# A change to a kernel

A Trainium2 kernel in raw Bass. Each change is traced through the code before it is run; then its result is given, and at the end why.

## The inputs

From the reference program:

~~~python
D_MODEL = 1024
BATCH = 1
SEQ = 256
DEPTH = 2
HEAD_DIM = 64
NSA_HEADS = 4
DIFF_HEADS = 4
FOX_HEADS = 8
NSA_WIDTH = NSA_HEADS * HEAD_DIM
DIFF_WIDTH = DIFF_HEADS * HEAD_DIM
FOX_WIDTH = FOX_HEADS * HEAD_DIM
MIX_WIDTH = NSA_WIDTH + DIFF_WIDTH + FOX_WIDTH
NSA_KV_HEADS = 1
NSA_GROUP = NSA_HEADS // NSA_KV_HEADS
NSA_BRANCHES = 3
CMP_BLOCK = 32
CMP_STRIDE = 16
CMP_HIDDEN = 256
SLC_BLOCK = 64
SLC_TOPK = 16
WINDOW = 512
DIFF_QK_DIM = HEAD_DIM // 2
DIFF_V_DIM = HEAD_DIM
D_FF = 2752
PLE_DIM = 256
ROPE_THETA = 10000.0
QUERY_BLOCK = 128
SLC_QUERY_BLOCK = 32
LN_EPS = 1e-5
NEG_BIG = -1e30
DEEPNORM_ALPHA = (2.0 * DEPTH) ** 0.25
DEEPNORM_BETA = (8.0 * DEPTH) ** -0.25
IN_SPLITS = (
    NSA_WIDTH,
    6 * NSA_KV_HEADS * HEAD_DIM,
    NSA_BRANCHES * NSA_HEADS,
    2 * DIFF_HEADS * DIFF_QK_DIM,
    2 * DIFF_HEADS * DIFF_QK_DIM,
    DIFF_HEADS * DIFF_V_DIM,
    FOX_WIDTH, FOX_WIDTH, FOX_WIDTH,
    FOX_HEADS,
)
IN_COLS = sum(IN_SPLITS)
N_MOD = 9
def setup_inputs(seed=0):
    out = dict(first_inputs(seed))
    for name, value in second_inputs(seed + 1).items():
        if name != "x":
            out[name + "_2"] = value
    return out
def setup_inputs(seed=0):
    import zlib
    import numpy as np
    out = dict(_drawn_inputs(seed))
    spreads = {}
    factors = {'fox_b_f': 51.448,
     'nsa_pos_k': 200.0,
     'nsa_pos_v': 200.0,
     'nsa_phi_k1': 28.798,
     'nsa_phi_k2': 28.361,
     'diff_lambda': 5.678,
     'diff_subln_g': 176.418,
     'ple_b_gate': 22.853,
     'conv_pw1_b_2': 8.0,
     'conv_dw_b_2': 6.09,
     'conv_ln_g_2': 3.005,
     'conv_ln_b_2': 8.0,
     'conv_pw2_b_2': 5.129,
     'attn_sink_2': 8.0,
     'nsa_phi_v1': 3.256,
     'nsa_phi_v2': 2.95}
    for name, (base, spread) in spreads.items():
        noise = np.random.default_rng([zlib.crc32(name.encode()), seed]).standard_normal(out[name].shape)
        drawn = base * np.exp(spread * noise) if base else spread * noise
        out[name] = __import__('jax').numpy.asarray(drawn.astype(out[name].dtype))
    for name, factor in factors.items():
        out[name] = (out[name] * factor).astype(out[name].dtype)
    return out
~~~

## The kernel

This version passes the check below. Parts that the changes do not touch are left out, as marked.

~~~python
import math
from contextlib import ExitStack
import numpy as np
import concourse.bass as bass
from concourse import mybir
P = 128
D = 1024
KT = D // P
S = 256
ST = S // P
DEPTH = 2
FF = 2816
# ... lines 13 to 18 left out
GROUPS = 18
# ... lines 20 to 22 left out
NC = (S - CMP_BLOCK) // CMP_STRIDE + 1
# ... lines 24 to 29 left out
NMOD = 9
# ... lines 31 to 54 left out
def lay_constants(inp):
# ... lines 56 to 87 left out
    seen = (ends[None, None, :] <= np.arange(S).reshape(ST, P).T[:, :, None])
# ... lines 89 to 92 left out
    def cols(a):
# ... lines 94 to 117 left out
def stream():
# ... lines 119 to 128 left out
    fills = [("ada", l, g, 8, True) for l in range(DEPTH) for g in range(GROUPS)][::-1]
# ... lines 130 to 174 left out
def lay_weights(inp):
# ... lines 176 to 222 left out
    items = list(stream())
# ... lines 224 to 231 left out
    for kind, key, t, n, _ in items:
# ... lines 233 to 243 left out
        elif kind == "ada":
            parts = [once("ada", key, lambda: by_k(inp["ada_w_2"][key]))[:, :, t * Q:t * Q + Q].reshape(P, -1)]
        elif kind == "phi":
            parts = [np.concatenate([inp[m][key].reshape(CMP_BLOCK, 64, HID).transpose(1, 0, 2)
                                     for m in ("nsa_phi_k1", "nsa_phi_v1")], axis=0).reshape(P, -1)]
        elif kind == "phi2":
# ... lines 250 to 262 left out
class Seen:
    def __init__(self):
        self.at = {}
    def __call__(self, sem, n=1):
        self.at[sem.name] = self.at.get(sem.name, 0) + n
        return self.at[sem.name]
    def now(self, sem):
        return self.at.get(sem.name, 0)
def build(nc, weights, consts, x_in, ctx_in, p_in, out, n_quarters):
# ... lines 272 to 274 left out
    with ExitStack() as stack:
        def sb(name, shape, dt=F32):
            return stack.enter_context(nc.sbuf_tensor(name, shape, dt))
        def sem(name):
            return stack.enter_context(nc.semaphore(name))
        ps = stack.enter_context(nc.psum_tensor("ps", [P, 8, 512], F32))
# ... lines 281 to 286 left out
        zh = sb("zh", [P, KT, 512])
        zl = sb("zl", [P, KT, 512])
# ... lines 289 to 291 left out
        std = sb("std", [P, 512])
        row_buf = sb("row_buf", [P, Q])
        mods_raw = sb("mods_raw", [P, NMOD, KT, 2])
        mods = sb("mods", [P, NMOD, KT, 2])
# ... lines 296 to 303 left out
        sc = sb("sc", [P, ST, 4, PITCH])
# ... lines 305 to 311 left out
        gates = sb("gates", [P, ST, 12])
        lam_t = sb("lam_t", [P, 64])
        lam_s = sb("lam_s", [P, 4])
        subg = sb("subg", [P, 64])
        neg_max = sb("neg_max", [P, 32, 2])
# ... lines 317 to 322 stand in the diff
            n = int(np.prod(shape))
            names = " ".join("abcd"[:len(shape)])
# ... lines 325 to 328 left out
        val = carve(4608, ST, V_ALL)
        probs = carve(6400, 3, 512)
        probs_t = carve(7936, 2, 512)
        heads = carve(8960, ST, D)
# ... lines 333 to 335 left out
        pc_t = carve(7680, ST, P)
        tmp = gated
        square = hidden
        wide = hidden[:, KT:2 * KT, :]
# ... lines 340 to 345 left out
        def c(name, rows=slice(0, P)):
            s, w = place[name]
            return cst[rows, s:s + w]
        def r(ap):
            return ap.bitcast(F32R)
# ... lines 351 to 362 left out
        stat_ready = sem("stat_ready")
        y_ready = sem("y_ready")
        dev_ready = sem("dev_ready")
        sq_ready = sem("sq_ready")
# ... lines 367 to 372 stand in the diff
        dve_step = sem("dve_step")
        act_step = sem("act_step")
# ... lines 375 to 461 left out
        def fills_before(l, n):
            return GROUPS * l + 6 * n + (4 if (n, l) != (2, 1) else 6)
        def has_fill(n, l):
            return (n, l) not in ((0, 0), (2, 1))
# ... lines 466 to 471 left out
        def pieces(T):
            return [(k, h, cols) for k in range(KT) for h, cols in enumerate(halves(T))]
# ... lines 474 to 534 left out
        class PE:
            def __init__(self, pe):
# ... lines 537 to 539 left out
                self.fills = 0
                self.turns = 0
            def start(self):
                pass
            def split_x(self, T):
                pass
            def coming_input(self, T):
                return [self.seen(in_ready, T // S) for _ in range(KT)]
# ... lines 548 to 553 left out
            def z(self, k, cols):
                return zh[:, k, cols], zl[:, k, cols]
# ... lines 556 to 570 left out
            def group(self, outs, T, lap=None, coming=None):
                for a in range(2):
                    quarters = []
                    for i in range(4):
                        k = 4 * a + i
                        for n, (o, first) in enumerate(outs):
                            if i == 0:
                                quarters.append(self.quarter(lap))
                            if coming and n == 0:
                                self.pe.wait_ge(in_ready, coming[k])
# ... lines 581 to 590 left out
                return [(ps[:, j % 4, g * S:g * S + S], g == 0) for g in range(2)]
            def ffn(self, T, rms=False):
                pe = self.pe
# ... lines 594 to 602 stand in the diff
                            outs = self.gate_up(j, T) if j > 1 else self.gate_up(0, T) + self.gate_up(1, T)
                            self.group(outs, T, i, coming if j == 1 else None)
                self.q, self.split = q0 + 4 * FT, s0 + 4 * FT
# ... lines 606 to 635 left out
            def stat(self, T, bank, ready, src, k, pair):
                if not pair or k % 2 == 0:
                    self.pe.wait_ge(ready, self.seen(ready))
                m = self.mm(ps[:, bank, 0:T], c("mean"), src[:, k, 0:T], k == 0, k == KT - 1, skip_group_check=True)
                if k == KT - 1:
                    m.then_inc(stat_ready, 1)
            def follow(self, T, d, rms):
                if rms:
                    if d >= 2:
                        self.stat(T, 0, sq_ready, square, d - 2, False)
                elif d >= 3 and d % 2 == 1:
                    for k in (d - 3, d - 2):
                        self.stat(T, 0, z_ready, wide, k, True)
            def stats(self, T, bank, ready, per, src):
                for k in range(KT):
                    if k % 2 == 0:
                        self.pe.wait_ge(ready, self.seen(ready, per))
                    m = self.mm(ps[:, bank, 0:T], c("mean"), src[:, k, 0:T], k == 0, k == KT - 1)
                m.then_inc(stat_ready, 1)
            def turn_rows(self, bank):
                if self.turns == self.fills:
# ... lines 657 to 664 left out
            def fill(self, rows=4, cols=6):
                self.turn_rows(cols)
                if self.fills == 0:
                    self.pe.wait_ge(cs_ready, 1)
                for k in range(KT):
                    w = self.raw_quarter()
                    strip = slice(32 * (k % 4), 32 * (k % 4) + 32)
                    self.done(self.mm(ps[strip, rows, :], cs[:, k, :], w, k < 4, k >= 4))
                self.fills += 1
            def fills_out(self):
                if self.fills:
                    self.pe.wait_ge(rows_taken, self.fills)
                if self.turns:
                    self.pe.wait_ge(cols_taken, self.turns)
            def post_norm(self, scale, eps, g, b):
                for k in (6, 7):
                    self.stat(S, 0, z_ready, wide, k, True)
                self.fill(2, 3)
# ... lines 683 to 696 stand in the diff
            def ple(self, l):
                self.pe.wait_ge(rest_landed, 32)
                for k in range(2):
# ... lines 700 to 707 left out
                self.fills_out()
                self.group([(ps[:, d, 0:S], True) for d in range(4)], S, coming=coming)
                for d in range(4, KT):
                    self.pe.wait_ge(sig_ready, self.seen.now(sig_ready) + d - 3)
                    self.tile(ps[:, d % 4, S:512], S)
                self.seen(sig_ready, KT)
                if l == DEPTH - 1:
                    self.pe.wait_ge(res_ready, 4 * DEPTH)
                    self.fill()
            def mixer(self, l):
                pe, seen = self.pe, self.seen
                coming = self.coming_input(S)
                pr0 = seen.now(proj_ready)
                self.fills_out()
                for n in range(9):
# ... lines 723 to 727 left out
                    for d in range(2):
                        o = ps[:, n % 4, d * S:d * S + S]
                        if 2 * n + d != T_FORGET:
# ... lines 731 to 736 stand in the diff
                        for t in range(ST):
                            for k in range(KT):
                                m = self.mm(ps[:, 7, 12 * t:12 * t + 12], x[:, k, t * P:t * P + P], wk[k][:, 32:44], k == 0, k == KT - 1)
                                if t == ST - 1 and k == KT - 2:
                                    self.done(m)
                        self.done(m)
                for n in range(3):
                    pe.wait_ge(proj_ready, pr0 + 9 + n - 3)
                    self.values(ps[:, (9 + n) % 4, :], range(ST))
                pe.wait_ge(val_ready, seen.now(val_ready) + 2)
                for a in range(2):
                    h, lo = self.quarter()
                    for t in range(ST):
# ... lines 750 to 756 left out
                self.fills_out()
# ... lines 758 to 786 left out
                for t in range(ST):
# ... lines 788 to 792 left out
                self.fill(0, 1)
                pe.wait_ge(cmp_probs, seen(cmp_probs))
                for t in range(ST):
                    m = nc.tensor.transpose(ps[:, 7, t * P:t * P + P], sc[:, t, :, :].rearrange("p a b -> p (a b)"), c("ident"))
                m.then_inc(cmp_turned, 1)
                self.fill(4, 3)
                pe.wait_ge(cmp_t, seen(cmp_t))
                for t in range(ST):
# ... lines 801 to 806 left out
                self.fills_out()
# ... lines 808 to 848 left out
            def jobs(self, n, maps, scores, blocks, v_of, kbs):
                pe, seen = self.pe, self.seen
                e0, p0, o0 = seen.now(exp_done), seen.now(probs_t_ready), seen.now(out_taken)
# ... lines 852 to 874 left out
            def turn_heads(self):
                pe, seen = self.pe, self.seen
                pe.wait_ge(heads_whole, seen(heads_whole))
                for t in range(ST):
# ... lines 879 to 882 left out
                pe.wait_ge(in_ready, seen(in_ready, 4))
# ... lines 884 to 887 left out
            def residual(self, T, g):
                pass
            def conv(self):
                pe, seen = self.pe, self.seen
                coming = self.coming_input(512)
                for n in range(KT):
                    if n >= 2:
                        pe.wait_ge(conv_taken, seen.now(conv_taken) + n - 1)
                    self.group([(ps[:, 2 * (n % 2) + g, :], True) for g in range(2)], 512, coming=coming if n == 0 else None)
                    for _ in range(CONV_FILLS[n]):
                        self.fill(6, 7)
                seen(conv_taken, KT)
                self.stats(512, 0, z_ready, 2, conv_out)
                self.fill(6, 7)
                self.stats(512, 1, sq_ready, 1, square)
                self.fill(6, 7)
                coming = self.coming_input(S)
                self.fills_out()
# ... lines 906 to 912 stand in the diff
                pe.wait_ge(in_ready, seen.now(in_ready))
# ... lines 914 to 921 stand in the diff
                        for i in range(2):
                            k = 2 * a + i
# ... lines 924 to 932 left out
                for _ in range(LATE_FILLS):
                    self.fill(6, 7)
                self.fills_out()
                pe.wait_ge(rope_ready, seen(rope_ready, 5))
                pe.wait_ge(qk_low, seen(qk_low, 6))
                def scores(first):
                    pair = (first, first + 1)
                    for n, (a, b) in enumerate(((zh, zh), (zl, zh), (zh, zl))):
# ... lines 941 to 956 left out
            def finish(self):
                for k in (6, 7):
                    self.stat(S, 0, sq_ready, square, k, False)
# ... lines 960 to 962 left out
        class Act:
            def __init__(self, act):
# ... lines 965 to 969 left out
                self.fills = 0
                self.taken = 0
            def f(self, out, in_, func, **kw):
                return nc.scalar.activation(out, in_, func, **kw)
# ... lines 974 to 986 left out
            def ahead(self, n=0):
                while self.s < self.q + n + AHEAD:
                    self.high()
# ... lines 990 to 993 left out
            def split_x(self, T):
                if self.q:
                    self.ahead()
                for k in range(KT):
# ... lines 998 to 1003 stand in the diff
                    self.act.wait_ge(cs_cleared, 1)
                    self.f(r(pick_r[:]), c("pick"), ACT.Copy)
                    for dst, src in ((ident_r, "ident"), (low_r, "low"), (high_r, "high")):
                        self.f(r(dst[:]), c(src), ACT.Copy).then_inc(masks_ready, 1)
                    self.f(cs[:, :, 0:2], c("csil").rearrange("p (k c) -> p k c", k=KT), ACT.Silu).then_inc(cs_ready, 1)
            def ffn(self, T, rms=False):
                act, seen = self.act, self.seen
                h0 = seen(hidden_ready, RING if seen.now(hidden_ready) == 0 else 0)
                self.ahead()
                self.take_rows()
# ... lines 1014 to 1035 left out
            def take_rows(self):
                if self.taken == self.fills:
                    return
                self.act.wait_ge(quarter_done, self.rows_at + RING)
                if self.taken:
                    self.act.wait_ge(rows_turned, self.taken)
                self.taken += 1
                self.f(row_buf[:], ps[:, self.rows_bank, :], ACT.Copy).then_inc(rows_taken, 1)
            def fill(self, rows=4, cols=6):
                self.take_rows()
# ... lines 1046 to 1076 stand in the diff
                    if (n, l) != (0, 0) or k % 2 == 0:
                        act.wait_ge(res_ready, seen(res_ready, T // S if (n, l) != (0, 0) else 1))
                    self.f(square[:, k, 0:T], x[:, k, 0:T], ACT.Square).then_inc(sq_ready, 1)
                if self.by_tile:
# ... lines 1081 to 1091 stand in the diff
                self.ahead()
            def ple(self, l):
                self.q += 4
                self.ahead()
                self.take_rows()
                for d in range(KT):
# ... lines 1098 to 1104 left out
                    self.f(square[:, d, 0:S], ps[:, d % 4, d // 4 * S:d // 4 * S + S], ACT.Sigmoid,
                           bias=c(f"ple_b{l}")[:, d:d + 1]).then_inc(sig_ready, 1)
                if l == DEPTH - 1:
                    self.fill()
            def mixer(self, l):
                act, seen = self.act, self.seen
                self.ahead(4)
                self.take_rows()
# ... lines 1113 to 1126 left out
                self.f(fl[:, 1, :], fl[:, 1, :], ACT.Ln, bias=c("eps", slice(0, 8))[:, 3:4]).then_inc(forget_act, 1)
# ... lines 1128 to 1131 left out
                for t in FOXES:
                    self.f(r(halves_at(zh, t, 2)), proj[:, t:t + 2, :], ACT.Copy).then_inc(qk_high, 1)
                self.used(2)
                for t in ROPED:
                    act.wait_ge(rope_ready, seen(rope_ready))
                    self.f(r(halves_at(zh, t, 2)), proj[:, t:t + 2, :], ACT.Copy).then_inc(qk_high, 1)
# ... lines 1138 to 1151 left out
                self.fill(0, 1)
                act.wait_ge(cmp_turned, seen(cmp_turned))
                self.f(pc_t.rearrange("p t q -> p (t q)"), ps[:, 7, 0:S], ACT.Copy).then_inc(cmp_t, 1)
                self.take_rows()
                self.fill(4, 3)
                self.ahead()
                self.take_rows()
                def exps(j, b):
                    t, maps, _, _ = JOBS[j]
                    for m in range(2):
                        self.f(probs[:, b, m * S:m * S + (t + 1) * P], ps[:, score_bank(j), m * S:m * S + (t + 1) * P], ACT.Exp,
                               bias=neg_max[:, j, m:m + 1], accum_out=sums[:, j, m:m + 1]).then_inc(exp_done, 1)
                self.jobs(len(JOBS), exps)
                act.wait_ge(rms_in, seen(rms_in))
                self.f(rms[:], rms[:], ACT.Sqrt, bias=c("eps")[:, 1:2], scale=1.0 / 64).then_inc(rms_act, 1)
# ... lines 1167 to 1174 left out
            def jobs(self, n, exps):
                act, seen = self.act, self.seen
                m0, t0 = seen.now(max_ready), seen.now(turned)
# ... lines 1178 to 1183 left out
            def turn_heads(self):
                act, seen = self.act, self.seen
                for t in range(ST):
                    for b in range(2):
# ... lines 1188 to 1193 stand in the diff
                act, seen = self.act, self.seen
                for n in range(KT):
                    self.ahead(4)
                    self.take_rows()
                    self.used(4)
                    if n >= 2:
                        act.wait_ge(conv_taken, seen.now(conv_taken) + n - 1)
                    self.f(gated[:, n % 2, :], ps[:, 2 * (n % 2) + 1, :], ACT.Sigmoid,
                           bias=c("pw1_b")[:, KT + n:KT + n + 1]).then_inc(sig_ready, 1)
                    for _ in range(CONV_FILLS[n]):
                        self.fill(6, 7)
                    if n == 0:
                        continue
                    act.wait_ge(conv_taken, seen.now(conv_taken) + n + 1)
                    w = c("conv_w").rearrange("p (k t) -> p k t", k=KT)
                    for t in range(SIDE):
# ... lines 1210 to 1212 left out
                        self.f(side[:, at % 4, :].rearrange("p (a s) -> p a s", a=2), conv_in[:, n, :, t:t + S], ACT.Copy,
                               scale=w[:, n, t:t + 1]).then_inc(side_product, 1)
                        if t < 4 and n < KT - 1:
# ... lines 1216 to 1221 stand in the diff
                self.take_rows()
                act.wait_ge(stat_ready, seen(stat_ready, 2))
                self.f(std[:], ps[:, 1, :], ACT.Sqrt, bias=c("eps")[:, 2:3]).then_inc(std_ready, 1)
                self.fill(6, 7)
                for k in range(KT):
                    act.wait_ge(scaled_ready, seen(scaled_ready))
# ... lines 1228 to 1233 stand in the diff
                act, seen = self.act, self.seen
                for n in range(5):
                    self.used(4)
# ... lines 1237 to 1245 left out
                for n in range(5):
                    act.wait_ge(rope_ready, seen(rope_ready))
                    if n < 4:
                        self.f(r(flat(zh)[:, 512 * n:512 * n + 512]), q_at[:, 2 * n:2 * n + 2, :].rearrange("p a b -> p (a b)"), ACT.Copy).then_inc(qk_high, 1)
                    else:
                        for d in range(2):
                            self.f(r(flat(zh)[:, 2048 + 512 * d:2560 + 512 * d]), k_at[:, d, :], ACT.Copy).then_inc(qk_high, 1)
                for _ in range(LATE_FILLS):
                    self.fill(6, 7)
                self.take_rows()
                self.ahead()
                def exps(j, b):
                    self.f(probs[:, b, :], ps[:, score_bank(j), :], ACT.Exp, bias=neg_max[:, j, 0:1], accum_out=sums[:, j, 0:1]).then_inc(exp_done, 1)
                    t, p, g, i = JOBS2[j]
                    h = 4 * (2 * p + i) + g
                    self.f(sink_e[:, j:j + 1], c("sink")[:, h:h + 1], ACT.Exp, bias=neg_max[:, j, 0:1]).then_inc(sink_ready, 1)
                self.jobs(len(JOBS2), exps)
                self.turn_heads()
# ... lines 1264 to 1269 stand in the diff
                act.wait_ge(stat_ready, seen(stat_ready))
                self.f(std[:, 0:S], ps[:, 0, 0:S], ACT.Sqrt, bias=c("eps")[:, 2:3]).then_inc(std_ready, 1)
        @block.scalar
        def _(act):
            stages(Act(act))
        class Dve:
            def __init__(self, dve):
# ... lines 1277 to 1281 left out
                self.fills = 0
                self.taken = 0
# ... lines 1284 to 1296 left out
            def low(self, lap=None):
# ... lines 1298 to 1303 left out
                self.tt(r(low[:, q % RING, :]), raw[:, q % RING, :], high[:, q % RING, :], ALU.subtract).then_inc(low_ready, 1)
            def ahead(self, n=0):
                while self.s < self.q + n + AHEAD:
                    self.low()
# ... lines 1308 to 1311 left out
            def tt(self, out, a, b, op):
                return nc.vector.tensor_tensor(out, a, b, op)
            def stt(self, out, a, s, b, op0, op1):
                return nc.vector.scalar_tensor_tensor(out, a, s, b, op0, op1)
# ... lines 1316 to 1321 left out
            def lows(self, T, src):
                for k, h, cols in pieces(T):
                    self.dve.wait_ge(norm_ready, self.seen(norm_ready))
                    self.tt(r(zl[:, k, cols]), src[:, k, cols], zh[:, k, cols], ALU.subtract).then_inc(in_ready, 1)
            def ffn(self, T, rms=False):
# ... lines 1327 to 1329 left out
                s0, f0 = seen.now(silu_ready), seen.now(h_high)
                h = hidden[:].rearrange("p (i j) n -> p i j n", i=LOOPS)
                with v.Fori(0, LOOPS) as i:
                    for j in range(STEPS):
# ... lines 1334 to 1338 left out
                        if j in (7, 8):
                            v.wait_ge(h_high, i * 2 + (f0 + j - 6))
                            self.tt(r(h_split[:, j - 7, 1, 0:T]), hidden[:, j - 7, 0:T], h_split[:, j - 7, 0, 0:T], ALU.subtract).then_inc(h_low, 1)
# ... lines 1342 to 1344 left out
                for f in range(2, FT):
                    v.wait_ge(h_high, seen(h_high))
                    self.tt(r(h_split[:, f % 2, 1, 0:T]), hidden[:, f, 0:T], h_split[:, f % 2, 0, 0:T], ALU.subtract).then_inc(h_low, 1)
# ... lines 1348 to 1352 left out
            def y_wait(self, T, d):
                if self.by_tile:
                    self.used(2 if T == 512 else 4)
                elif d % 4 == 3:
# ... lines 1357 to 1359 left out
            def take_cols(self, bank):
                if self.taken == self.fills:
                    return
                g = self.taken % GROUPS
                self.taken += 1
                self.dve.wait_ge(rows_turned, self.taken)
                nc.vector.tensor_copy(mods_raw[:].rearrange("p a k c -> p (a k c)")[:, 8 * g:8 * g + 8], ps[:, bank, 0:8]).then_inc(cols_taken, 1)
                if g % 2 == 1:
                    self.dve.wait_ge(cols_taken, self.taken)
                    self.modulation((self.taken - 1) // GROUPS, g // 2)
            def fill(self, rows=4, cols=6):
# ... lines 1371 to 1376 stand in the diff
                if at % 3 == 1:
                    self.link(i)
                    gn = c(f"norm_g{l}")[:, at // 3 * KT:at // 3 * KT + KT].unsqueeze(2).broadcast_to([P, KT, 2])
                    i = self.stt(mod_a[:, at // 3], mods[:, at], 1.0, gn, ALU.add, ALU.mult)
                elif at in (2, 8):
                    self.link(i)
                    i = self.ts(mods[:, at], mods[:, at], 0.5, None, ALU.mult)
# ... lines 1384 to 1389 stand in the diff
                v.wait_ge(z_ready, seen(z_ready, 4))
                v.wait_ge(stat_ready, seen(stat_ready))
                for n in range(4):
                    self.tt(wide[:, 2 * n:2 * n + 2, 0:S], wide[:, 2 * n:2 * n + 2, 0:S],
                            ps[:, 0, 0:S].unsqueeze(1).broadcast_to([P, 2, S]), ALU.subtract).then_inc(dev_ready, 1)
                self.fill(2, 3)
                v.wait_ge(dev_ready, seen(dev_ready, 4))
                seen(stat_ready)
# ... lines 1398 to 1410 stand in the diff
            def pre_norm(self, T, n, l):
# ... lines 1412 to 1444 stand in the diff
                    v.wait_ge(sig_ready, seen(sig_ready, 2))
                    self.link(self.tt(square[:, 2 * n:2 * n + 2, 0:S], square[:, 2 * n:2 * n + 2, 0:S], y_bank(n), ALU.mult))
                    self.tt(x[:, 2 * n:2 * n + 2, 0:S], x[:, 2 * n:2 * n + 2, 0:S], square[:, 2 * n:2 * n + 2, 0:S], ALU.add).then_inc(res_ready, 1)
                v.wait_ge(res_ready, seen(res_ready, 4))
                if l == DEPTH - 1:
                    self.fill()
            def rotate(self, x2, bank, name):
# ... lines 1452 to 1457 left out
                self.tt(x2, x2, t, ALU.add).then_inc(rope_ready, 1)
                v.wait_ge(rope_ready, seen(rope_ready))
            def mixer(self, l):
# ... lines 1461 to 1465 left out
                nc.vector.tensor_reduce(lam_s[:, 0:2], lam_t[:].rearrange("p (a b) -> p a b", a=2), AX.X, ALU.add).then_inc(lam_in, 1)
# ... lines 1467 to 1469 left out
                self.link(self.ts(fl[:, 3, :], proj[0:8, T_FORGET, :], c(f"fox_b{l}", slice(0, 8)), None, ALU.add))
                self.ts(fl[:, 2, :], fl[:, 3, :], 0.0, None, ALU.min).then_inc(forget_in, 1)
                raw = proj[:, T_CMP, :]
                for half in range(2):
# ... lines 1474 to 1477 left out
                    self.tt(block_kv[rows, :, NC * half:NC * half + NC], window, pos, ALU.add).then_inc(blocks_ready, 1)
# ... lines 1479 to 1491 left out
                self.link(self.tt(fl[:, 3, :], fl[:, 1, :], fl[:, 2, :], ALU.subtract))
                nc.vector.tensor_tensor_scan(forget, fl[:, 3, :], fl[:, 3, :], 0.0, ALU.add, ALU.bypass).then_inc(forget_ready, 1)
                v.wait_ge(lam_act, seen(lam_act))
                self.link(self.stt(lam_s[:, 2:3], lam_s[:, 1:2], -lam_init, lam_s[:, 0:1], ALU.add, ALU.subtract))
                for t in FOXES + ROPED:
                    v.wait_ge(qk_high, seen(qk_high))
                    self.tt(r(halves_at(zl, t, 2)), proj[:, t:t + 2, :], halves_at(zh, t, 2), ALU.subtract).then_inc(qk_low, 1)
                v.wait_ge(forget_high, seen(forget_high, 2))
                for at in (32, 96):
                    self.tt(r(forget_r[at:at + 8, :]), forget, forget_r[0:8, :], ALU.subtract).then_inc(forget_low, 1)
# ... lines 1502 to 1512 left out
                self.tt(kc[:], kc[:], kc_t[:], ALU.add).then_inc(kc_ready, 1)
                v.wait_ge(cmp_scores, seen(cmp_scores))
                add = c("cmp_add").rearrange("p (t c) -> p t c", t=ST).unsqueeze(2).broadcast_to([P, ST, 2, NC])
                for i in range(2):
                    src = ps[:, 5 + i, 0:64].rearrange("p (t s c) -> p t s c", t=ST, s=2)[:, :, :, 0:NC]
# ... lines 1518 to 1520 left out
                self.tt(s3, s3, cmp_m[:].unsqueeze(2).broadcast_to([P, 8, NC]), ALU.subtract).then_inc(cmp_in, 1)
# ... lines 1522 to 1543 left out
                def take(j, b):
# ... lines 1545 to 1553 left out
                    src = ps[:, 5 + b, 0:P].rearrange("p (m d) -> p m d", m=2)
                    cf = coef[:, j, :].unsqueeze(2).broadcast_to([P, 2, 64])
                    v.wait_ge(out_ready, seen(out_ready))
                    if kind in ("fox", "diff0"):
                        self.tt(dst, src, cf, ALU.mult).then_inc(out_taken, 1)
                    else:
                        half = tmp[:, 0, 0:P].rearrange("p (m d) -> p m d", m=2)
                        self.tt(half, src, cf, ALU.mult).then_inc(out_taken, 1)
# ... lines 1562 to 1572 left out
                nc.vector.tensor_reduce(rms[:].rearrange("p (t h) -> p t h", t=ST), sq, AX.X, ALU.add).then_inc(rms_in, 1)
# ... lines 1574 to 1581 left out
            def turn_heads(self):
                v, seen = self.dve, self.seen
                for t in range(ST):
                    for b in range(2):
                        v.wait_ge(heads_ready, seen(heads_ready))
                        rows = slice(t * P, t * P + P)
                        self.tt(r(zl[:, 4 * b:4 * b + 4, rows]), ps[:, 2 * t + b, :].rearrange("p (k q) -> p k q", k=4),
                                zh[:, 4 * b:4 * b + 4, rows], ALU.subtract).then_inc(in_ready, 1)
# ... lines 1590 to 1606 left out
            def residual(self, T, g):
# ... lines 1608 to 1610 left out
                for k, h, cols in pieces(T):
                    if h == 0 and (T == 512 or k % 2 == 0):
                        self.y_wait(T, k if T == 512 else k + 1)
                    self.stt(x[:, k, cols], y_tile(T, k)[:, cols], mods[:, g, k, h:h + 1], x[:, k, cols], ALU.mult, ALU.add).then_inc(res_ready, 1)
                v.wait_ge(res_ready, seen(res_ready, KT * T // S))
            def conv(self):
# ... lines 1617 to 1622 left out
                def gate(n):
                    v.wait_ge(sig_ready, seen(sig_ready))
                    self.stt(conv_in[:, n, :, PAD:PAD + S], ps[:, 2 * (n % 2), :].rearrange("p (a s) -> p a s", a=2), c("pw1_b")[:, n:n + 1],
                             gated[:, n % 2, :].rearrange("p (a s) -> p a s", a=2), ALU.add, ALU.mult).then_inc(conv_taken, 1)
# ... lines 1627 to 1652 left out
                v.wait_ge(stat_ready, seen(stat_ready))
                for k in range(0, KT, 2):
                    self.tt(conv_out[:, k:k + 2, :], conv_out[:, k:k + 2, :], ps[:, 0, :].unsqueeze(1).broadcast_to([P, 2, 512]), ALU.subtract).then_inc(dev_ready, 1)
# ... lines 1656 to 1658 left out
                v.wait_ge(std_ready, seen(std_ready))
                self.link(nc.vector.reciprocal(rstd[:], std[:]))
                for k in range(KT):
                    self.stt(conv_out[:, k, :], conv_out[:, k, :], c("conv_ln_g")[:, k:k + 1], rstd[:], ALU.mult, ALU.mult).then_inc(scaled_ready, 1)
                self.fill(6, 7)
                for k in range(KT):
                    v.wait_ge(norm_ready, seen(norm_ready))
                    self.tt(r(zl[:, k, :]), conv_out[:, k, :], zh[:, k, :], ALU.subtract).then_inc(in_ready, 1)
# ... lines 1667 to 1679 left out
            def attention(self):
# ... lines 1681 to 1688 left out
                for n in range(6):
                    v.wait_ge(qk_high, seen(qk_high))
                    at = slice(512 * n, 512 * n + 512)
                    src = q_at[:, 2 * n:2 * n + 2, :].rearrange("p a b -> p (a b)") if n < 4 else k_at[:, n - 4, :]
                    self.tt(r(flat(zl)[:, at]), src, flat(zh)[:, at], ALU.subtract).then_inc(qk_low, 1)
# ... lines 1694 to 1715 left out
            def finish(self):
                v, seen = self.dve, self.seen
                v.wait_ge(std_ready, seen(std_ready))
# ... lines 1719 to 1726 left out
        def _(pool):
# ... lines 1728 to 1735 left out
            def low_of(n, i):
                q = starts[n] + i
                pool.wait_ge(high_ready, sum(not a for a in RAW[:q + 1]))
                nc.gpsimd.tensor_tensor(r(low[:, q % RING, :]), raw[:, q % RING, :], high[:, q % RING, :], ALU.subtract).then_inc(low_ready, 1)
# ... lines 1740 to 1742 left out
            for n in range(1, KT):
                part = conv_out[:, n, :]
                for t in range(SIDE):
# ... lines 1746 to 1749 left out
                    if t == 0:
                        nc.gpsimd.tensor_scalar(part, side[:, at % 4, :], c("conv_b")[:, n:n + 1], None, ALU.add).then_inc(side_added, 1)
                    else:
                        nc.gpsimd.tensor_tensor(part, part, side[:, at % 4, :], ALU.add).then_inc(side_added, 1)
# ... lines 1754 to 1757 left out
            pool.dma_start(out, wide[:, :, 0:S]).then_inc(stored, 16)
# ... lines 1759 to 1779 left out
~~~

## The check

Each version is built for the chip and then run in the instruction-level simulator with its race detector on. The run must end, and the outputs must be finite and agree with the reference within bounds. A version can fail by a data race, a semaphore race, a deadlock, NaN or inf, wrong values, a read of memory that it has not written, or a refusal by the build. The simulator fills memory that was never written with NaN and refuses most reads of bytes that still belong to an earlier tile.

## Change 1, to the kernel above

~~~diff
--- before.py
+++ after.py
@@ -317,6 +317,7 @@
         sums = sb("sums", [P, 32, 2])
         coef = sb("coef", [P, 32, 2])
         sink_e = sb("sink_e", [P, 32])
+        spare = sb("spare", [P, 1])
         rms = sb("rms", [P, 8])
         rstd = std
         def carve_of(flat, start, *shape):
@@ -367,6 +368,7 @@
         std_ready = sem("std_ready")
         scaled_ready = sem("scaled_ready")
         norm_ready = sem("norm_ready")
+        shifted = sem("shifted")
         in_ready = sem("in_ready")
         sig_ready = sem("sig_ready")
         res_ready = sem("res_ready")
@@ -594,9 +596,12 @@
                 h0 = self.seen(hidden_ready, RING if self.seen.now(hidden_ready) == 0 else 0)
                 coming = self.coming_input(T)
                 q0, s0 = self.q, self.split
-                self.fills_out()
+                if T < 512:
+                    self.fills_out()
                 with pe.Fori(0, LOOPS) as i:
                     for j in range(STEPS):
+                        if T == 512 and j == 3:
+                            self.fills_out()
                         prev = j - 4 if j >= 4 else max(n for n in range(STEPS) if n % 4 == j) - STEPS
                         pe.wait_ge(hidden_ready, i * STEPS + (h0 + prev + 1))
                         if j > 0:
@@ -683,14 +688,10 @@
                 for k in range(KT):
                     self.stat(S, 1, sq_ready, square, k, True)
             def pre_norm(self, T, n, l):
-                if (n, l) == (0, 0):
-                    for k in range(KT):
-                        self.stat(T, 0, sq_ready, square, k, False)
-                else:
-                    if has_fill(n, l):
-                        self.fill(1, 2)
-                    for k in (6, 7):
-                        self.stat(T, 0, sq_ready, square, k, False)
+                for k in range(KT) if (n, l) == (0, 0) else (6, 7):
+                    self.stat(T, 0, sq_ready, square, k, False)
+                if has_fill(n, l):
+                    self.fill(6, 7)
                 if self.turns < fills_before(l, n):
                     self.turn_rows(3)
                 assert self.turns >= fills_before(l, n)
@@ -731,6 +732,7 @@
                             self.tile(o, S)
                             continue
                         w = [self.raw_quarter(), self.raw_quarter()]
+                        pe.wait_ge(shifted, KT * (3 * l + 1))
                         wk = [w[k // 4][:, k % 4 * P:k % 4 * P + P] for k in range(KT)]
                         for k in range(KT):
                             self.mm(o[0:8, :], wk[k][:, 0:8], x[:, k, 0:S], k == 0, k == KT - 1)
@@ -906,7 +908,6 @@
                 self.square_product(512, coming)
             def attention(self):
                 pe, seen = self.pe, self.seen
-                self.fills_out()
                 i0 = seen.now(in_ready)
                 seen(in_ready, 2 * KT)
                 self.group([(ps[:, 0, 0:S], True), (ps[:, 0, S:512], False)], S, coming=[i0 + 2 * k + 1 for k in range(KT)])
@@ -914,8 +915,7 @@
                 for n in range(2, 10):
                     o = ps[:, n // 2, n % 2 * S:n % 2 * S + S] if n < 8 else ps[:, 4 + n % 2, :]
                     self.tile(o, S if n < 8 else 512)
-                for i in range(2):
-                    pass
+                self.fills_out()
                 for a in range(4):
                     h, lo = self.quarter()
                     for t in range(4):
@@ -998,6 +998,7 @@
                     if self.q and k % 2 == 0:
                         self.act.wait_ge(res_ready, self.seen(res_ready))
                     self.f(r(zh[:, k, 0:T]), x[:, k, 0:T], ACT.Copy).then_inc(norm_ready, 1)
+                self.seen(in_ready, KT * T // S)
                 if not self.q:
                     self.ahead()
                     self.act.wait_ge(consts_landed, 16)
@@ -1046,31 +1047,39 @@
                 self.q += KT
                 self.rows_at, self.rows_bank = self.q, rows
                 self.fills += 1
+            def root_first(self):
+                self.f(spare[:], c("eps")[:, 0:1], ACT.Sqrt)
             def scaled(self, T, func, bias, splits):
                 for n, (k, h, cols) in enumerate(pieces(T)):
                     self.act.wait_ge(scaled_ready, self.seen(scaled_ready))
-                    b = bias(k, h)
-                    self.f(r(zh[:, k, cols]), self.src[:, k, cols], func, bias=b)
-                    self.f(self.src[:, k, cols], self.src[:, k, cols], func, bias=b).then_inc(norm_ready, 1)
+                    self.f(r(zh[:, k, cols]), self.src[:, k, cols], func, bias=bias(k, h)).then_inc(norm_ready, 1)
                     if n in splits:
                         self.ahead(splits.index(n) - 4)
+                self.seen(in_ready, len(pieces(T)))
             def post_norm(self, scale, eps, g, b):
                 act, seen = self.act, self.seen
+                self.root_first()
                 for k in range(0, KT, 2):
                     act.wait_ge(dev_ready, seen(dev_ready))
                     self.f(square[:, k:k + 2, 0:S], wide[:, k:k + 2, 0:S], ACT.Square).then_inc(sq_ready, 1)
                 self.fill(2, 3)
                 self.ahead(-5)
-                self.take_rows()
                 act.wait_ge(stat_ready, seen(stat_ready, 2))
                 self.f(std[:, 0:S], ps[:, 1, 0:S], ACT.Sqrt, bias=c("eps")[:, eps:eps + 1]).then_inc(std_ready, 1)
+                self.take_rows()
                 self.src = x
                 self.scaled(S, ACT.Identity, lambda k, h: b[:, k:k + 1], (0, 2, 4, 6))
-                self.ahead()
+                i0 = seen.now(in_ready) - KT
+                for k in range(KT):
+                    act.wait_ge(in_ready, i0 + k + 1)
+                    self.f(x[:, k, 0:S], x[:, k, 0:S], ACT.Identity, bias=b[:, k:k + 1]).then_inc(shifted, 1)
+                    if k % 2 == 1:
+                        self.ahead(k // 2 - 3)
             def pre_norm(self, T, n, l):
                 act, seen = self.act, self.seen
                 if (n, l) == (0, 0):
                     act.wait_ge(rest_landed, 32)
+                self.root_first()
                 for k in range(KT):
                     if self.by_tile:
                         self.ahead(min(2 * k + 6, 2 * KT + 2))
@@ -1081,11 +1090,15 @@
                     self.q += 2 * KT
                     self.by_tile = False
                 if has_fill(n, l):
-                    self.fill(1, 2)
+                    self.fill(6, 7)
+                elif self.taken < self.fills:
+                    self.take_rows()
+                self.ahead(-7 if T == 512 else -5)
+                act.wait_ge(stat_ready, seen(stat_ready))
+                self.f(std[:, 0:T], ps[:, 0, 0:T], ACT.Sqrt, bias=c("eps")[:, 2:3]).then_inc(std_ready, 1)
                 self.ahead(-5)
                 self.take_rows()
-                act.wait_ge(stat_ready, seen(stat_ready))
-                self.f(std[:, 0:T], ps[:, 0, 0:T], ACT.Sqrt, bias=c("eps")[:, 2:3]).then_inc(std_ready, 1)
+                self.ahead(-4)
                 act.wait_ge(mods_ready, 9 * l + 3 * n + 1)
                 self.src = wide
                 self.scaled(T, ACT.Identity, lambda k, h: mods[:, 3 * n, k, h:h + 1], (1, 4, 7, 10) if T == 512 else (0, 2, 4, 6))
@@ -1188,6 +1201,7 @@
                         act.wait_ge(heads_turned, seen(heads_turned))
                         self.f(r(zh[:, 4 * b:4 * b + 4, t * P:t * P + P]), ps[:, 2 * t + b, :].rearrange("p (k q) -> p k q", k=4),
                                ACT.Copy).then_inc(heads_ready, 1)
+                seen(in_ready, 2 * ST)
             def residual(self, T, g):
                 pass
             def conv(self):
@@ -1216,6 +1230,7 @@
                             self.ahead(t + 1 - AHEAD)
                 seen(conv_taken, KT)
                 self.fill(6, 7)
+                self.root_first()
                 for k in range(0, KT, 2):
                     act.wait_ge(dev_ready, seen(dev_ready))
                     self.f(square[:, k:k + 2, :], conv_out[:, k:k + 2, :], ACT.Square).then_inc(sq_ready, 1)
@@ -1228,6 +1243,7 @@
                     self.f(conv_out[:, k, :], conv_out[:, k, :], ACT.Silu, bias=c("conv_ln_b")[:, k:k + 1]).then_inc(act_step, 1)
                     act.wait_ge(act_step, seen(act_step))
                     self.f(r(zh[:, k, :]), conv_out[:, k, :], ACT.Copy).then_inc(norm_ready, 1)
+                seen(in_ready, KT)
                 self.take_rows()
                 self.by_tile = True
             def attention(self):
@@ -1264,6 +1280,7 @@
                 self.by_tile = True
             def finish(self):
                 act, seen = self.act, self.seen
+                self.root_first()
                 for k in range(KT):
                     act.wait_ge(res_ready, seen(res_ready))
                     self.f(square[:, k, 0:S], x[:, k, 0:S], ACT.Square).then_inc(sq_ready, 1)
@@ -1371,6 +1388,9 @@
                 self.take_cols(cols)
                 self.q += KT
                 self.fills += 1
+            def filled(self):
+                self.q += KT
+                self.fills += 1
             def modulation(self, l, at):
                 b = c(f"ada_b{l}")[:, at * KT:at * KT + KT].unsqueeze(2).broadcast_to([P, KT, 2])
                 i = self.tt(mods[:, at], mods_raw[:, at], b, ALU.add)
@@ -1384,6 +1404,9 @@
                 i.then_inc(mods_ready, 1)
             def post_norm(self, scale, eps, g, b):
                 v, seen = self.dve, self.seen
+                if seen.now(shifted):
+                    v.wait_ge(shifted, seen.now(shifted))
+                seen(shifted, KT)
                 for n in range(4):
                     self.y_wait(S, 2 * n + 1)
                     self.stt(wide[:, 2 * n:2 * n + 2, 0:S], x[:, 2 * n:2 * n + 2, 0:S], scale, y_bank(n), ALU.mult, ALU.add).then_inc(z_ready, 1)
@@ -1398,13 +1421,13 @@
                 self.ahead(-5)
                 v.wait_ge(std_ready, seen(std_ready))
                 self.link(nc.vector.reciprocal(rstd[:, 0:S], std[:, 0:S]))
-                for m in range(KT + 2):
+                for m in range(KT + 1):
                     if m < KT:
                         self.stt(x[:, m, 0:S], wide[:, m, 0:S], g[:, m:m + 1], rstd[:, 0:S], ALU.mult, ALU.mult).then_inc(scaled_ready, 1)
-                    if m >= 2:
-                        k = m - 2
+                    if m >= 1:
+                        k = m - 1
                         v.wait_ge(norm_ready, seen(norm_ready))
-                        self.tt(r(zl[:, k, 0:S]), x[:, k, 0:S], zh[:, k, 0:S], ALU.subtract).then_inc(in_ready, 1)
+                        self.stt(r(zl[:, k, 0:S]), x[:, k, 0:S], b[:, k:k + 1], zh[:, k, 0:S], ALU.add, ALU.subtract).then_inc(in_ready, 1)
                         if k in (1, 3, 5, 7):
                             self.ahead(k // 2 - 4)
                 self.ahead()
@@ -1412,33 +1435,38 @@
                 v, seen = self.dve, self.seen
                 if (n, l) == (0, 0):
                     v.wait_ge(rest_landed, 32)
-                if has_fill(n, l):
-                    self.fill(1, 2)
-                if self.taken < fills_before(l, n):
+                if not has_fill(n, l):
                     self.take_cols(3)
                 assert self.taken >= fills_before(l, n)
-                self.ahead(-5)
+                if has_fill(n, l):
+                    self.filled()
+                self.ahead(-7 if T == 512 else -5)
                 v.wait_ge(mods_ready, 9 * l + 3 * n + 2)
                 v.wait_ge(std_ready, seen(std_ready))
                 seen(stat_ready)
                 self.link(nc.vector.reciprocal(rstd[:, 0:T], std[:, 0:T]))
                 items = pieces(T)
                 per = T // S
-                for m in range(len(items) + 2):
+                for m in range(len(items) + 1):
                     if m < len(items):
                         k, h, cols = items[m]
                         self.stt(wide[:, k, cols], x[:, k, cols], mod_a[:, n, k, h:h + 1], rstd[:, cols], ALU.mult, ALU.mult).then_inc(scaled_ready, 1)
-                    if m >= 2:
-                        k, h, cols = items[m - 2]
+                    if m >= 1:
+                        k, h, cols = items[m - 1]
                         v.wait_ge(norm_ready, seen(norm_ready))
-                        self.tt(r(zl[:, k, cols]), wide[:, k, cols], zh[:, k, cols], ALU.subtract).then_inc(in_ready, 1)
+                        self.stt(r(zl[:, k, cols]), wide[:, k, cols], mods[:, 3 * n, k, h:h + 1], zh[:, k, cols], ALU.add, ALU.subtract).then_inc(in_ready, 1)
+                        if k == 0 and h == per - 1:
+                            self.ahead(-4)
                         if k in (1, 3, 5, 7) and h == per - 1:
                             self.ahead(k // 2 - 4)
+                if has_fill(n, l):
+                    self.take_cols(7)
                 self.ahead()
             def ple(self, l):
                 v, seen = self.dve, self.seen
                 self.q += 4
                 self.ahead()
+                v.wait_ge(shifted, seen.now(shifted))
                 for n in range(4):
                     self.ahead(4)
                     self.q += 4
~~~

### Trace

1. Hunks in diff order.
- `spare`, 4 bytes per partition; semaphore `shifted`.
- PE `ffn`: `fills_out` moves to j == 3 when T == 512.
- PE `pre_norm`: the fill moves after the stats, banks 1/2 become 6/7.
- PE mixer: `pe.wait_ge(shifted, KT * (3 * l + 1))` before the forget tile reads `x`.
- PE `attention`: `fills_out` moves after the q/k tiles.
- ACT: `in_ready` bookkeeping, `root_first`, `scaled` writes only `zh`, `post_norm` shifts `x` in place afterwards, and `pre_norm` is reordered.
- DVE: `filled`, waits on `shifted`, `zl` formed by `stt` with the bias, lag 2 becomes 1, and `take_cols` in `pre_norm` is rearranged.

2. `shifted` counts. ACT adds 8 per `post_norm`. DVE records `seen(shifted, KT)` and waits for the previous total before reading `x`. The mixer wants 8 for l=0 and 32 for l=1, which is three `post_norm`s per layer plus one. DVE `ple` waits for `seen.now(shifted)` before `x + square`. The PE forget and gate products both follow the new wait. Readers of `x` after `post_norm` in the printed lines are covered.

3. Does ACT's in-place shift of `x` race with DVE's read for `zl`? ACT waits `act.wait_ge(in_ready, i0 + k + 1)`, and the k-th `in_ready` of that norm sits on the DVE instruction that reads `x[:, k]`. The base needs exact counts: `lows` gives KT*T//S, `scaled` gives len(pieces), `turn_heads` gives 4 = 2*ST, and conv gives KT. ACT's added `seen` calls match each of these. Ordered.

4. Values of `zl`. Formerly src+b was written back and then zh subtracted. Now `(x + b) - zh` goes in one instruction, with a [P,1] pointer scalar and SBUF operands. This is legal and computes in fp32. In `pre_norm`, `mods[:, 3 * n, k, h:h + 1]` is covered by `mods_ready` at 9l+3n+2. `wide` stays unshifted, and the printed consumers use `zh`/`zl`.

5. Lag 1: DVE issues item 0, item 1, then waits for norm 0. ACT needs only scaled 0. At the end m = 8 waits for norm 7, whose `scaled_ready` came at m = 7. No cycle. `ahead` targets: ACT reaches -4..-1 inside `scaled`, DVE asks for -4..-1 after k=1,3,5,7, and ACT reaches 0 after the eighth `in_ready`. DVE's final `ahead()` can then proceed.

6. `spare` is only written, from `eps`, after `consts_landed`. Its repeated writes are all on ACT, and between two of them ACT waits for `stat_ready`, which PE raises after waiting for `sq_ready` of ACT's Squares, issued after the earlier write. No other engine touches it.

7. Now the fill protocol. A PE fill first turns the previous rows, then produces new ones, so after any run of fills turns = fills - 1. DVE's `fill` likewise calls `take_cols` first, leaving taken = fills - 1. `take_cols` returns only if `self.taken == self.fills`. Otherwise it increments taken and waits `rows_turned >= self.taken`.

8. When does `pre_norm(…, 0, 0)` run? ACT waits there on `res_ready` once per pair of k, which matches the four paired increments of `ple`. It also waits on `rest_landed`. So it follows the last `ple`. Fills visible by then are three `post_norm` fills per layer (6), mixer `fill(0, 1)` and `fill(4, 3)` per layer (4), and one from `ple` at l == DEPTH-1, giving 11. Unprinted mixer lines might add more; call the number F, at least 11. Every fill leaves turns = F-1, taken = F-1.

9. PE at (0,0): `has_fill(0, 0)` is false. `fills_before(0, 0)` = 18*0 + 0 + 4 = 4. The test `self.turns < 4` with turns = F-1 >= 10 is false, so `turn_rows(3)` is not called. `rows_turned` stays at F-1. The `ple` method ends with `self.fill()`, and nothing printed in between turns again; `split_x` on PE is `pass`.

10. DVE at (0,0), old code: `if self.taken < fills_before(l, n)` was 10 < 4, false, so nothing was taken. New code: `if not has_fill(n, l): self.take_cols(3)`. With taken 10 and fills 11 there is no early return. Taken becomes 11 and DVE waits `rows_turned >= 11`. The PE has done 10 turns.

11. Could the PE reach the next turn while DVE waits? Its next printed turn is the fill in `pre_norm` for (1,0), after `ffn(512)`. `ffn` takes `coming = self.coming_input(T)` and its group waits on `in_ready` for the first pieces. Those increments come from DVE's `zl` instructions, later in this same `pre_norm`, after the blocked `take_cols`. ACT can take the rows (`elif self.taken < self.fills`), but that increments `rows_taken`, not `rows_turned`. ACT then waits for `scaled_ready`, also DVE's. The circle is closed: DVE waits for PE's turn, PE for DVE's `in_ready`. The left-out body of `turn_rows` does not matter, since it is not called. `stages` is unseen, but an extra common fill there would leave the same lag of one.

12. Other places. At (2,1) the PE does turn (35 < 36), so `take_cols(3)` matches. At (1,0) after a full take, taken 11 >= 10 would satisfy the moved assert. Later asserts depend on `CONV_FILLS`, whose value is left out. For has-fill norms, `take_cols(7)` at the end matches bank 7 of PE's `fill(6, 7)`.

13. Weighing. The `shifted` and `zl` rewrite closes on its waits. The unconditional `take_cols(3)` at (0,0) has no matching turn on any schedule and precedes the first `zl` of the second model. The forecast is a deadlock there.

Verdict before the run: it deadlocks (chance of passing: 7 in 100).

### Result

The version deadlocked.

~~~text
DeadlockException: Deadlock detected!
simulate(): machine quiescent with 12 timeline(s) still parked — deadlock:
  Core 0: DVE waits for PE, PE waits for PL, PL waits for DVE.
  The program has branches, so an instruction said to be still to come may never run.
  Core 0: DVE is stuck at I-28339 (TensorCopy, kernel.py:1383): rows_turned (Sem190) is 10 and must be >= 11. PE I-12653 (Matmult, kernel.py:551) would add 1, but comes 1149 instructions after I-11338, where PE is stuck; 25 more instructions would add to it.
  Core 0: PE is stuck at I-11338 (EventSemaphore, just before kernel.py:551): low_ready (Sem116) is 688 and must be >= 689. PL I-31670 (TensorTensor, kernel.py:1767) would add 1, but comes 1 instruction after I-31669, where PL is stuck; 439 more instructions would add to it.
  Core 0: PL is s
~~~

## Trying a fix

Step 10 found it: DVE's unconditional `take_cols(3)` at (0, 0) wants `rows_turned` 11; PE made 10. PE is parked on `low_ready` 688 of 689, through PL, not on step 11's `in_ready`; PL's line is cut. The take needs PE's own `fills_before` test.

~~~diff
--- before.py
+++ after.py
@@ -1436,5 +1436,5 @@
                 if (n, l) == (0, 0):
                     v.wait_ge(rest_landed, 32)
-                if not has_fill(n, l):
+                if not has_fill(n, l) and self.taken < fills_before(l, n):
                     self.take_cols(3)
                 assert self.taken >= fills_before(l, n)
~~~

At (0, 0) the test is 10 < 4, so DVE takes nothing, as PE turns nothing. At (1, 0) the assert is 10 >= 10, and `take_cols(7)` meets the eleventh turn in bank 7. At (2, 1), 35 < 36 keeps both sides. The risk is the second model, which has not yet run: the `ahead` targets and the moved `fills_out` depend on left-out lines. The counts close, so a pass is likelier. Chance of passing: 80 in 100.

The patched version passed the check.

The run confirms the cure in the simulator: with DVE and PE testing alike at the norms without a fill, the second model ends with correct outputs (the patched version was not run on a chip). Nothing of the change is given up except the take at (0, 0), which had no turn to match; no order is added. ACT's `elif self.taken < self.fills` needs no mending: its wait asks for turns already made. The forecast's doubt about left-out lines did not come true.

## Why change 1 failed

The rule comes from the code: every take needs a turn that can run without anything that DVE does after its wait for that turn. Before the change, DVE's test `self.taken < fills_before(l, n)` mirrored PE's test on `self.turns`, so both engines decided alike where no turn was due. A chip would hang too, since the Trainium skill on debugging hangs lists unsatisfiable semaphore waits as a cause (not run).

The trace in hindsight. Steps 8 to 10 decided it, and the message bears out their counts. Step 11 is false in one leg, "PE for DVE's `in_ready`": PE stood at `low_ready`, which by the message a Pool instruction would raise; DVE's `low` raises it too. In `group` the call `self.quarter(lap)` stands before the `in_ready` wait; that this is the call where PE stopped is likely, not named. That a circle closes, and its DVE end, are right. The result settles step 8's doubt about unseen mixer fills: there are none before this point. Step 8 leaned on the unseen `stages` order. The pass of the patched version settles, for the simulator, the `shifted` and `zl` rewrite of steps 2 to 5 and the later asserts that step 12 left open.

To carry over. When a handshake step is made conditional separately on several engines and the change alters the test on one, evaluate both tests at each call, including the one where no step is due, and check that the producer's matching step exists and can run without anything that the consumer does after its wait.
